# A change to a kernel

A Trainium2 kernel in Tile. Each change is traced through the code before it is run; then its result is given, and at the end why.

## The inputs

From the reference program:

~~~python
D_MODEL = 2048
BATCH = 1
SEQ = 512
DEPTH = 1
D_MIX = D_MODEL
D_CONV = D_MIX // 2
CONV_WIDTH = 3
N_HEADS = 8
HEAD_DIM = 128
D_ATTN = N_HEADS * HEAD_DIM
N_KV_HEADS = 2
GQA_GROUP = N_HEADS // N_KV_HEADS
D_KV = N_KV_HEADS * HEAD_DIM
N_BRANCH = 3
CMP_LEN = 32
CMP_STRIDE = 16
CMP_HIDDEN = 256
SLC_LEN = 64
N_SLC = 16
WINDOW = 512
Q_BLOCK = 128
ROPE_THETA = 10000.0
D_FF = 4 * D_MODEL
EPS = 1e-6
FORCE_BONUS = 1e4
D_IN = 3 * D_CONV + D_ATTN + 2 * N_BRANCH * D_KV + N_BRANCH * N_HEADS
kernel_name = "hybrid_shortconv_nsa_adaln_block"
_drawn_inputs = setup_inputs
def setup_inputs(seed: int = 0) -> dict:
    key = jax.random.key(seed)
    ks = jax.random.split(key, 24)
    f32 = jnp.float32
    def nrm(k, shape, s):
        return jax.random.normal(k, shape, f32) * s
    L = DEPTH
    return {
        "x": nrm(ks[0], (BATCH, SEQ, D_MODEL), 1.0),
        "c": nrm(ks[1], (BATCH, D_MODEL), 1.0),
        "w_ada": nrm(ks[2], (L, D_MODEL, 6 * D_MODEL), 0.5 * D_MODEL ** -0.5),
        "b_ada": nrm(ks[3], (L, 6 * D_MODEL), 0.02),
        "norm1_g": 1.0 + nrm(ks[4], (L, D_MODEL), 0.02),
        "w_in": nrm(ks[5], (L, D_MODEL, D_IN), D_MODEL ** -0.5),
        "conv_w": nrm(ks[6], (L, CONV_WIDTH, D_CONV), CONV_WIDTH ** -0.5),
        "conv_b": nrm(ks[7], (L, D_CONV), 0.02),
        "cmp_pe_k": nrm(ks[8], (L, CMP_LEN, HEAD_DIM), 0.1),
        "cmp_pe_v": nrm(ks[9], (L, CMP_LEN, HEAD_DIM), 0.1),
        "cmp_w1_k": nrm(ks[10], (L, CMP_LEN * HEAD_DIM, CMP_HIDDEN), (CMP_LEN * HEAD_DIM) ** -0.5),
        "cmp_w2_k": nrm(ks[11], (L, CMP_HIDDEN, HEAD_DIM), CMP_HIDDEN ** -0.5),
        "cmp_w1_v": nrm(ks[12], (L, CMP_LEN * HEAD_DIM, CMP_HIDDEN), (CMP_LEN * HEAD_DIM) ** -0.5),
        "cmp_w2_v": nrm(ks[13], (L, CMP_HIDDEN, HEAD_DIM), CMP_HIDDEN ** -0.5),
        "gnorm_conv_g": 1.0 + nrm(ks[14], (L, D_CONV), 0.02),
        "gnorm_attn_g": 1.0 + nrm(ks[15], (L, D_ATTN), 0.02),
        "w_out": nrm(ks[16], (L, D_MIX, D_MODEL), D_MIX ** -0.5),
        "norm2_g": 1.0 + nrm(ks[17], (L, D_MODEL), 0.02),
        "w_ff1": nrm(ks[18], (L, D_MODEL, D_FF), D_MODEL ** -0.5),
        "w_ff2": nrm(ks[19], (L, D_FF, D_MODEL), D_FF ** -0.5),
        "normf_g": 1.0 + nrm(ks[20], (D_MODEL,), 0.02),
    }
def setup_inputs(seed=0):
    import zlib
    import numpy as np
    out = dict(_drawn_inputs(seed))
    spreads = {}
    factors = {'norm1_g': 7.133,
     'conv_b': 191.53,
     'cmp_pe_k': 8.0,
     'cmp_pe_v': 13.234,
     'gnorm_conv_g': 112.316,
     'gnorm_attn_g': 109.901,
     'norm2_g': 18.091,
     'normf_g': 24.011}
    for name, (base, spread) in spreads.items():
        noise = np.random.default_rng([zlib.crc32(name.encode()), seed]).standard_normal(out[name].shape)
        drawn = base * np.exp(spread * noise) if base else spread * noise
        out[name] = __import__('jax').numpy.asarray(drawn.astype(out[name].dtype))
    for name, factor in factors.items():
        out[name] = (out[name] * factor).astype(out[name].dtype)
    return out
~~~

## The kernel

This version passes the check below. Parts that the changes do not touch are left out, as marked.

~~~python
import math
from itertools import cycle
from contextlib import ExitStack
import concourse.bass as bass
import concourse.tile as tile
from concourse import mybir
from concourse._compat import with_exitstack
F32 = mybir.dt.float32
F32R = mybir.dt.float32r
BF16 = mybir.dt.bfloat16
AF = mybir.ActivationFunctionType
OP = mybir.AluOpType
AX = mybir.AxisListType
P = 128
T = 512
D = 2048
NK = D // P
# ... lines 18 to 20 left out
NQ = T // P
# ... lines 22 to 29 left out
SHIFT = 16
VEC_W = 336 + 88
CST_W = 1281 - 1152 + 80
NMAIN = 29
NSIDE = 7
# ... lines 35 to 41 stand in the diff
LATER = 1.3
BURST = 1.0
SPARE = 2.0
# ... lines 45 to 63 stand in the diff
            setattr(self, e, Order.Engine(self, e, getattr(tc.nc, e)))
    class Engine:
        def __init__(self, order, name, real):
            self.order, self.name, self.real = order, name, real
        def __getattr__(self, op):
# ... lines 69 to 72 left out
    def extent(ap):
# ... lines 74 to 80 left out
        size = 0
        while dims and dims[0][0] <= size + 1 and len(dims) > 0:
            s, n = dims.pop(0)
            size += (n - 1) * s
        runs = 1
        for _, n in dims:
            runs *= n
        if runs > 16:
            return ap.name, ((lo, lo + size + sum((n - 1) * s for s, n in dims)),)
# ... lines 90 to 92 left out
        return ap.name, tuple((x, x + size) for x in starts)
# ... lines 94 to 102 left out
        for _, c in list(ap.ap)[1:]:
            n *= c
        return n
    def price(self, eng, op, out, ins, kw):
        n = Order.width(out)
        if "dma" in op:
            return (0.42 if eng == "sync" else 0.55), 0.0
        if eng == "tensor":
            if op == "matmul" and ins[0].name.startswith("ones"):
                return n * 0.0017, 0.2
            if op == "matmul" and ins[0].dtype == F32:
                return max(self.wide[0], n * self.wide[1]) * out.shape[0] / P, 0.2
            return (0.109 if op == "transpose" else max(0.1, n * self.pace)), 0.2
        if eng == "scalar":
            aps = len(ins) - 1
            more = 0.1 if kw.get("accum_out") is not None else 0.0
# ... lines 119 to 121 left out
        if op == "tensor_reduce":
            rows = max(Order.width(x) for x in ins)
# ... lines 124 to 133 left out
    def record(self, eng, op, real, args, kw):
        is_ap = lambda x: hasattr(x, "dep_tracking_offset")
        aps = [(k, v) for k, v in list(enumerate(args)) + list(kw.items()) if is_ap(v)]
        outs = [v for k, v in aps if k in (0, "out", "accum_out")]
        ins = [v for k, v in aps if k not in (0, "out", "accum_out")]
        x = Order.Node()
        x.i, x.eng, x.call = len(self.nodes), eng, (lambda: real(*args, **kw))
        x.cost, x.lag = self.price(eng, op, outs[0], ins, kw)
        x.cost += self.extra
        x.size = outs[0].nbytes() if "dma" in op else 0
        if outs[0].name.startswith("g"):
            x.size *= 1.3
        x.loose, x.preds, x.succs, x.born = self.loose, set(), [], []
        x.lane, x.slack, x.due = self.lane, self.slack, self.due
        read = {ap.name for ap in ins}
        for ap in outs + ins:
# ... lines 150 to 152 left out
            if name not in self.seen:
# ... lines 154 to 157 left out
                elif ap.space != bass.MemoryType.DRAM and name not in read and name not in self.outer:
# ... lines 159 to 161 left out
                    else:
                        ring = self.rings.setdefault(tag, [])
# ... lines 164 to 180 left out
        x.preds.update(self.seen[ap.name][0] for ap in outs + ins
                       if self.seen.get(ap.name) and ap.space != bass.MemoryType.DRAM)
        x.preds.discard(x.i)
        self.nodes.append(x)
    def keep(self, tile):
        self.kept.add(tile.name)
    def emit(self):
        nodes = self.nodes
        t, ideal, fixed, best = 0.0, {}, None, None
        for x in nodes:
# ... lines 191 to 193 left out
            for i in x.preds:
                nodes[i].succs.append(x.i)
        for n in range(self.passes):
# ... lines 197 to 199 left out
            ideal = {x.i: x.begin for x in nodes if x.eng == "tensor" and not x.loose}
            if n % 4 == 3:
                end = total
                for i in sorted(ideal, key=lambda i: -ideal[i]):
                    end -= nodes[i].cost
                    ideal[i] = min(ideal[i], end)
            t = total
            fixed = sorted(ideal, key=lambda i: (ideal[i], i)) if n % 2 == 0 else None
        self.total = best[0], sum(x.cost for x in nodes if x.eng == "tensor"), t
        for begin, i in best[1]:
            nodes[i].begin = begin
        prev = None
        for _, i in sorted(best[1]):
            ins = self.tc.keep_in_program_order(nodes[i].call())
            if nodes[i].born:
                if prev is not None:
                    self.tc.add_manual_dep(
                        ins.ins, prev.ins.name,
                        mybir.DependencyInfo(mybir.DependencyClass.NoSync, mybir.DependencyReason.DATA),
                        reason="slot order")
                prev = ins
    def plan(self, ideal, t, fixed):
        nodes = self.nodes
# ... lines 223 to 227 left out
        mine = sorted((n for x in nodes for n in x.born), key=lambda n: int(n.rsplit("_", 1)[1]))
        rank = {n: k for k, n in enumerate(mine)}
        for x in reversed(nodes):
            move = x.cost + x.lag if not x.size else 2.5 + x.size / Order.RATE
            x.late = min([nodes[s].late - (move if nodes[s].eng != x.eng or x.eng not in ("tensor", "vector") else x.cost)
                          for s in x.succs] + [ideal.get(x.i, t + 10.0 - x.due)])
        free = dict.fromkeys(("tensor", "vector", "scalar", "sync", "gpsimd"), 0.0)
        wire = 0.0
        ready = {e: [] for e in free}
        lanes = {}
        for i in fixed or [x.i for x in nodes if x.eng == "tensor" and not x.loose]:
            lanes.setdefault(0 if fixed else nodes[i].lane, []).append(i)
        for lane in lanes.values():
            lane.reverse()
        slots = sorted([0.0] * (self.count - len(self.outer)))
# ... lines 243 to 245 left out
        for x in nodes:
            x.left, x.ready = len(x.preds), 0.0
# ... lines 248 to 250 left out
        while len(out) < len(nodes):
            best = None
            for e in free:
                c = [(x, 0, None) for x in ready[e]]
                if e == "tensor":
                    c = [(x, -1, None) for x in ready[e]]
                    c += [(nodes[q[-1]], k, q) for k, q in lanes.items() if q and not nodes[q[-1]].left]
                for x, k, q in c:
                    at = max(free[e], x.ready + x.slack, wire - 2.0 if x.size else 0.0)
# ... lines 260 to 264 left out
                    key = (at, k, x.late, x.i)
# ... lines 266 to 270 left out
                q.pop()
            else:
                ready[e].remove(x)
            x.begin = at
            free[e] = at + x.cost
# ... lines 276 to 283 stand in the diff
                    if len(given) < len(mine):
                        given.append(max([end] + given[-1:]))
            for s in x.succs:
                y = nodes[s]
                y.left -= 1
                y.ready = max(y.ready, free[e] if e == y.eng and e in ("tensor", "vector") else end)
# ... lines 290 to 294 left out
def hybrid_layer(ctx: ExitStack, tc: tile.TileContext, a, out):
    nc = tc.nc
    PSUM = bass.MemoryType.PSUM
    consts = ctx.enter_context(tc.tile_pool(name="consts", bufs=1))
    small = ctx.enter_context(tc.tile_pool(name="small", bufs=4))
    mainp = ctx.enter_context(tc.tile_pool(name="mainp", bufs=NMAIN))
    dram = ctx.enter_context(tc.tile_pool(name="dram", bufs=1, space=bass.MemoryType.DRAM))
    front = ExitStack()
    attc = front.enter_context(tc.tile_pool(name="attc", bufs=1))
    stage = front.enter_context(tc.tile_pool(name="stage", bufs=2))
    def slot(dtype=F32, name="m"):
        return mainp.tile([P, SLOT], dtype, name=name, tag="m")
    def pair(dtype=F32, name="m"):
        return slot(dtype, name)[:, :2 * T].rearrange("p (a b) -> p a b", a=2)
# ... lines 309 to 313 left out
    vec = consts.tile([P, VEC_W], F32, name="vec")[:, :V_END]
# ... lines 315 to 318 left out
    def filler(engine, by=None):
        by = ones[:, None, :].to_broadcast([P, NQ, P]) if by is None else by
        cols = fill if len(by.shape) == 3 else fill[:, :by.shape[-1]]
        return engine.matmul(cols, ones, by, start=True, stop=True)
    tc.keep_in_program_order(nc.vector.memset(ones, 1.0))
    tc.keep_in_program_order(nc.vector.memset(eps, EPS))
    tc.keep_in_program_order(nc.scalar.activation(junk, eps, AF.Tanh))
# ... lines 326 to 332 stand in the diff
    accums = cycle([small.tile([P, T], F32, name="sacc", tag="acc2k", bufs=2) for _ in range(2)])
    kslc = [attc.tile([P, 2, 32 + T], F32R, name=f"kslc{g}") for g in range(NG)]
    vcmp = attc.tile([P, NG, 2, P], F32R, name="vcmp")
    causal = attc.tile([P, T], F32, name="causal")
# ... lines 337 to 347 left out
    class lane:
        def __init__(self, n):
            self.n = n
# ... lines 351 to 359 left out
    class floating:
        def __enter__(self):
            order.loose = True
        def __exit__(self, *_):
            order.loose = False
    def weights(src, cols=1024, spare=False, fast=False, stand=0.0):
        raw = next(wraw)[:, :cols]
        order.slack = stand
        nc.sync.dma_start(out=raw, in_=src)
        order.slack = 0.0
        wh, wl = (slot(F32R, name="sw") for _ in range(2)) if spare else next(whl)
# ... lines 371 to 373 left out
        else:
            nc.scalar.activation(wh, raw, AF.Copy)
        nc.vector.tensor_tensor(out=wl, in0=raw, in1=wh.bitcast(F32), op=OP.subtract)
        return wh, wl
    def split(dst, src):
        nc.scalar.activation(dst[:, 0], src, AF.Copy)
# ... lines 380 to 384 left out
    ident = vec[:, V_ID:V_END]
    nc.sync.dma_start(out=vec, in_=a["vec"][:, :V_END])
    ring = [slot(name="wa")[:, :1024] for _ in range(NWA)]
    lead_w = ring[:2]
    for i in range(2):
        nc.sync.dma_start(out=lead_w[i], in_=a["w_ada"][2 * M_SC1 * NK + i])
    cst = attc.tile([P, CST_W], F32, name="cst")[:, :C_END - C_CMASK]
    cmask = cst[:, :C_ROW - C_CMASK].rearrange("p (b n) -> p b n", b=NQ)
    rowv = cst[:, C_ROW - C_CMASK:]
    rot = pair(name="rot")
    cos, sin = rot[:, 0], rot[:, 1]
# ... lines 396 to 401 stand in the diff
    sc = small.tile([P, NK], F32, name="sc", bufs=1)
    nc.vector.tensor_tensor(out=sc, in0=half, in1=vec[:, V_C:V_ID], op=OP.mult)
    nc.scalar.activation(junk, half[:, 0:1], AF.Sqrt)
    first_b = small.tile([P, NK], F32, name="bg", bufs=1)
    nc.vector.scalar_tensor_tensor(out=first_b, in0=vec[:, V_BADA + M_SC1 * NK:V_BADA + M_SC1 * NK + NK], scalar=1.0,
                                   in1=vec[:, V_N1:V_N1 + NK], op0=OP.add, op1=OP.mult)
    part_done = set()
    turn = [2]
# ... lines 410 to 426 stand in the diff
                return
            c = slice(which * NK, which * NK + NK)
            v = late[:, LATE[which]]
            nc.vector.tensor_tensor(out=mod[:, c], in0=v[:, 0], in1=v[:, 1], op=OP.add)
            nc.vector.tensor_tensor(out=mod[:, c], in0=mod[:, c], in1=vec[:, V_BADA + c.start:V_BADA + c.stop],
                                    op=OP.add)
            return
        b = vec[:, V_BADA + n:V_BADA + n + 1]
        if which == M_SC1:
            nc.scalar.activation(acc[0], acc[0], AF.Identity, bias=acc[1])
            nc.scalar.activation(aff[:, k:k + 1], acc[0], AF.Identity, scale=vec[:, V_N1 + k:V_N1 + k + 1],
                                 bias=first_b[:, k:k + 1])
        else:
            nc.scalar.activation(acc[0], acc[0], AF.Identity, bias=acc[1])
            nc.scalar.activation(mod[:, n:n + 1], acc[0], AF.Identity, bias=b)
    def ada_steps(n):
        acc = halves_of(n)
        for i in range(2):
            w = ring[turn[0] % (4 if 0 in part_done else NWA)]
            turn[0] += 1
            order.slack = SLACK if n // NK not in (M_SC1, M_SH1) else 0.0
            nc.sync.dma_start(out=w, in_=a["w_ada"][2 * n + i])
            order.slack = 0.0
            dot(w, i, acc)
            order.slack = 0.0
            if i:
                bias_in(n, acc)
            yield 1.25
    def col(which, k):
        return mod[:, which * NK + k:which * NK + k + 1]
    def row_norm(bank, square, width, dst, t0=0, t1=NQ, slack=0.0, spread=0.0, table=None):
        total = bank()
        order.slack = slack
        for t in range(t0, t1):
            nc.tensor.matmul(total[:, t:t + 1], square[:, t * P:(t + 1) * P], ones[:, 0:1],
                             start=True, stop=True)
            order.slack = 0.0
        return row_bcast(bank, total[:, t0:t1], width, dst[:, t0 * P:t1 * P], spread, table)
    def row_bcast(bank, total, width, dst, spread=0.0, table=None):
        n = total.shape[-1]
        rs = small.tile([P, NQ], F32, name="rs")[:, :n]
        order.extra = TABLE if table is not None else 0.0
        nc.scalar.activation(rs, total, AF.Sqrt, scale=1.0 / width, bias=eps)
        if table is not None:
            nc.scalar.activation(junk, eps, table)
            order.nodes[-1].preds.add(order.nodes[-2].i)
        order.extra = 0.0
        nc.vector.reciprocal(rs, rs)
        ps = bank()
        order.slack = spread
        for t in range(n):
            nc.tensor.matmul(ps[:, t * P:(t + 1) * P], rs[:, t:t + 1].to_broadcast([P, P]), ident,
                             start=True, stop=True)
            order.slack = 0.0
        if dst is not None:
            nc.scalar.activation(dst, ps[:, :n * P], AF.Copy)
        return ps
    def modulate(x, k, which, sh):
        t = temp(name="tmod")[:, :x.shape[-1]]
        nc.scalar.activation(t, x, AF.Identity, scale=aff[:, which * NK + k:which * NK + k + 1],
                                 bias=col(sh, k))
        return t
    def scale_col(which, k, sc, g, n=1):
        nc.vector.scalar_tensor_tensor(out=aff[:, which * NK + k:which * NK + k + n],
                                       in0=mod[:, sc * NK + k:sc * NK + k + n], scalar=1.0,
                                       in1=vec[:, g + k:g + k + n], op0=OP.add, op1=OP.mult)
    side = proj.enter_context(tc.tile_pool(name="side", bufs=NSIDE, reuse_waits="tile"))
    spreads = [bank() for _ in range(4)]
    lead = bank()
    def across(dst, cols, slack=0.0):
        order.slack = slack
        for t in range(cols.shape[-1]):
            nc.tensor.matmul(dst[:, t * P:(t + 1) * P], cols[:, t:t + 1].to_broadcast([P, P]), ident,
                             start=t == 0, stop=True, skip_group_check=True)
            order.slack = 0.0
    for i in range(2):
        across(spreads[i], sc[:, NQ * i:NQ * i + NQ])
    for c in range(NK):
        o = c % 4 * 32
        nc.tensor.matmul(lead[o:o + 32, :P], sc[:, c:c + 1].to_broadcast([P, 32]),
                         lead_w[c // 8][:, c % 8 * P:c % 8 * P + P], start=c < 4, stop=c >= NK - 4)
    row = temp(name="row")[:, :P]
    nc.scalar.activation(row, lead[:, :P], AF.Copy, scale=1.0 / 32)
    across(spreads[2], sc[:, 2 * NQ:3 * NQ])
    nc.tensor.matmul(lead[:, P:P + 1], row, ones[:, 0:1], start=True, stop=True)
# ... lines 512 to 518 stand in the diff
            nc.scalar.activation(cs[i // 2][:, i % 2], spreads[i], AF.Copy)
# ... lines 520 to 526 stand in the diff
    def raw_tokens(k):
        if k % 2 == 0:
            nc.sync.dma_start(out=xs[k // 2], in_=a["xt"][k // 2])
# ... lines 530 to 535 stand in the diff
            nc.scalar.activation(u[:, 0], t, AF.Copy)
        nc.vector.tensor_tensor(out=u[:, 1], in0=t, in1=u[:, 0].bitcast(F32), op=OP.subtract)
        us.append(len(order.nodes) - 1)
    def squares(i):
        if 2 * i >= NU:
# ... lines 541 to 548 stand in the diff
            nc.vector.tensor_tensor(out=norm[0], in0=norm[0], in1=sq, op=OP.add)
    def root(st):
        sq = norm[0]
        nc.vector.tensor_tensor(out=sq[:, 0], in0=sq[:, 0], in1=sq[:, 1], op=OP.add)
        with floating():
            order.slack = ROOM
            for t in range(NQ):
                nc.tensor.matmul(st[:, t:t + 1], sq[:, 0, t * P:(t + 1) * P], ones[:, 0:1], start=t == 0, stop=True,
                                 skip_group_check=True)
                order.slack = 0.0
            rs = small.tile([P, NQ], F32, name="rs")
            nc.scalar.activation(rs, st[:, :NQ], AF.Sqrt, scale=1.0 / D, bias=eps)
            nc.vector.reciprocal(rs, rs)
            across(st, rs, ROOM)
        nc.scalar.activation(rb, st, AF.Copy)
    def tokens(k):
        x = xs[k // 2][:, k % 2]
        order.slack = STAND if k > NU + 1 else 0.0
        nc.vector.tensor_tensor(out=x, in0=x, in1=rb, op=OP.mult)
        order.slack = 0.0
        h = sides[k % NSIDE] if NU <= k < NU + NSIDE else pair(F32R, name="h_m")
        t = modulate(x, k, 0, M_SH1)
        nc.scalar.activation(h[:, 0], t, AF.Copy)
        return k, h, t
    def low(k, h, t):
        nc.vector.tensor_tensor(out=h[:, 1], in0=t, in1=h[:, 0].bitcast(F32), op=OP.subtract)
        hs[k] = h
    wb = small.tile([P, 16], F32, name="wb", bufs=1)
    def shifted():
        while spare[0] is None:
# ... lines 579 to 597 stand in the diff
    def rope(dst, ps):
        t = pair(name="rt")
        nc.vector.tensor_tensor(out=t[:, 0], in0=ps, in1=cos, op=OP.mult)
        yield 0.65
        nc.vector.tensor_tensor(out=t[0:64, 1], in0=ps[64:128], in1=sin[64:128], op=OP.mult)
        yield 0.65
        nc.vector.tensor_tensor(out=t[64:128, 1], in0=ps[0:64], in1=sin[0:64], op=OP.mult)
        yield 0.65
        nc.vector.tensor_tensor(out=dst, in0=t[:, 0], in1=t[:, 1], op=OP.add)
        yield 0.65
    def rope_split(dst, ps, scale):
        t = temp(name="rs2")
        yield from rope(t, ps)
        nc.scalar.activation(dst[:, 0], t, AF.Copy, scale=scale)
        yield 0.0
        nc.vector.scalar_tensor_tensor(out=dst[:, 1], in0=t, scalar=scale, in1=dst[:, 0].bitcast(F32),
                                           op0=OP.mult, op1=OP.subtract)
        yield 0.65
    kc, kwin = [], []
    def keys():
        kk = pair(name="kc")
        kc.extend(kk[:, g] for g in range(NG))
        for g in range(NG):
            yield from rope(kc[g], part[0, g])
        for g in range(NG):
# ... lines 623 to 625 left out
            for a_, b_ in zip(*pairs):
                yield a_ + b_
    def work():
        late = None
        for k in range(NU, NK):
            for w in (M_SC1, M_SH1):
                for n, cost in enumerate(ada_steps(w * NK + k)):
                    yield cost
                    if late is not None and n == 0:
                        low(*late)
                        late = None
                        yield 0.7
            late = tokens(k)
            yield 0.9
        low(*late)
        yield 0.7
        for k in range(NU):
            yield from ada_steps(M_SH1 * NK + k)
        yield from shifted()
        for k in range(NU):
            low(*tokens(k))
            yield 1.3
# ... lines 648 to 654 stand in the diff
    steps.append(("w_conv", 0))
    def blob(s):
        name, k = steps[s]
        return weights(a[name][k], cols=NCV * P if name == "w_cv" else 1024, fast=s == 0)
    raw_tokens(0)
    w = blob(0)
    for _ in ada_steps(M_SC1 * NK + 1):
        pass
    plain = list(range(NK // 2))
    flow = work()
    clock, ready = 0.0, 0.0
    for s, (name, k) in enumerate(steps[:-1]):
# ... lines 667 to 669 left out
        if (grp, k) in begins:
            ps = [bank() for _ in range(width)]
            for n in range(width) if k else ():
                if k == NU:
                    nc.vector.tensor_tensor(out=ps[n], in0=part[grp, n], in1=rb, op=OP.mult)
                elif n % 2:
                    nc.vector.tensor_copy(ps[n], part[grp, n])
                else:
                    nc.scalar.activation(ps[n], part[grp, n], AF.Copy)
            spare[0] = bank() if grp else None
        wh, wl = w
        h = sides[k] if k < NU else hs[k]
# ... lines 682 to 686 left out
        for n in range(width) if s not in BY_PART else ():
            c = slice(n * P, (n + 1) * P)
            mm3(ps[n], wh[:, c], wl[:, c], h[:, 0], h[:, 1], first, k == NK - 1, True)
        ready += 0.7 * width
        if s < NU - 1:
            raw_tokens(s + 1)
            w = blob(s + 1)
            if s + 2 < NU:
                for _ in ada_steps(M_SC1 * NK + s + 2):
                    pass
        else:
            w = blob(s + 1)
            clock += 1.2
            nxt = steps[s + 1][1]
            if s == 2 * NU - 2:
                while plain:
                    squares(plain.pop(0))
# ... lines 704 to 710 stand in the diff
                if (grp, n) not in part:
                    if n % 2 == 0:
                        pp = pair(name="part")
                    part[grp, n] = pp[:, n % 2]
                nc.scalar.activation(part[grp, n], ps[n], AF.Copy)
        while s >= 2 * NU and clock < ready - 1.0:
# ... lines 717 to 722 left out
    while hs[NU - 1] is None:
        next(flow)
    for grp in range(2):
        biased(grp)
    for cost in keys():
        pass
# ... lines 729 to 734 stand in the diff
        return next(others)
    def more_ada(n):
        for _ in range(min(n, len(todo))):
            m = todo.pop(0)
            acc = halves_of(m)
            for i in range(2):
                w = ring[turn[0] % 4]
                turn[0] += 1
                order.slack = SLACK
                nc.sync.dma_start(out=w, in_=a["w_ada"][2 * m + i])
                order.slack = 0.0
# ... lines 746 to 757 left out
    def project(src, tiles):
        ps = bank()
        for half in range(2):
            wh, wl = ahead.pop() if ahead else weights(src(half))
            for j in range(8):
                k = half * 8 + j
                s = slice(j * P, (j + 1) * P)
# ... lines 765 to 769 left out
    nc.sync.dma_start(out=cw2, in_=a["vec"][:, V_END:])
    def compress(srcs):
        parts = []
        for which, src in enumerate(srcs):
            pe = cw2[:, which * 32:which * 32 + 32]
            for hf in range(2):
                t = slot(name="ct")
# ... lines 777 to 786 left out
                yield
        def load(blk):
            both = []
            for which in range(2):
                w = slot(name="sw")[:, :1024]
                nc.sync.dma_start(out=w, in_=a["cmp_w1"][which * 8 + blk])
                both.append((w, len(order.nodes) - 1))
            return both
        ahead = [load(blk) for blk in range(2)]
        yield
        pc = other()
        for blks in ((0,), (1,), (2,), (3,), (4, 5), (6, 7)):
            needs = [i for n in range(len(blks)) for _, i in ahead[n]]
            for blk in blks:
                both = ahead.pop(0)
                for j in range(4):
                    l = blk * 4 + j
                    m = slice((l % 16) * 64, (l % 16) * 64 + 64)
                    for which in range(2):
                        order.slack = BURST if (blk, j, which) == (blks[0], 0, 0) else 0.0
                        nc.tensor.matmul(pc[which * 64:which * 64 + 64, :256], parts[2 * which + l // 16][:, m],
                                         both[which][0][:, j * 256:(j + 1) * 256], start=l == 0, stop=l == 31)
                        if (blk, j, which) == (blks[0], 0, 0):
                            order.nodes[-1].preds.update(needs)
            order.slack = 0.0
            while len(ahead) < 4 and blks[-1] + 1 + len(ahead) < 8 and (blks[0] > 1 or len(ahead) < 2):
                ahead.append(load(blks[-1] + 1 + len(ahead)))
            yield
        hid, tt = temp([P, 256], name="hid"), temp([P, 256], name="htt")
        nc.scalar.activation(hid, pc[:, :256], AF.Copy)
        nc.vector.tensor_tensor(out=tt, in0=hid, in1=hid, op=OP.mult)
        nc.vector.tensor_scalar(tt, tt, 0.044715, 1.0, op0=OP.mult, op1=OP.add)
        nc.vector.tensor_tensor(out=tt, in0=tt, in1=hid, op=OP.mult)
        nc.scalar.activation(tt, tt, AF.Tanh, scale=math.sqrt(2.0 / math.pi))
        nc.vector.tensor_scalar(tt, tt, 1.0, 0.5, op0=OP.add, op1=OP.mult)
        nc.vector.tensor_tensor(out=hid, in0=hid, in1=tt, op=OP.mult)
# ... lines 823 to 826 left out
        nc.scalar.activation(hidt.rearrange("p i n -> p (i n)"), pt[:, :2 * P], AF.Copy)
        yield
# ... lines 829 to 989 left out
    def attention(g, qb):
# ... lines 991 to 997 left out
        for b in (1, 2):
# ... lines 999 to 1003 left out
            for r in range(NR):
# ... lines 1005 to 1011 left out
                nc.vector.tensor_tensor_reduce(out=p[:, :L], in0=s[:, o:w], in1=causal[:, T - L:], scale=-1.0,
                                               scalar=BIG, op0=OP.add, op1=OP.min,
                                               accum_out=nm[:, r:r + 1])
                nc.scalar.activation(p[:, :L], p[:, :L], AF.Exp, bias=nm[:, r:r + 1], scale=-1.0,
                                     accum_out=sm[:, r:r + 1])
# ... lines 1017 to 1077 left out
        st = next(turned)
# ... lines 1079 to 1084 left out
    def attention_norm(q0, q1):
# ... lines 1086 to 1089 left out
        for y in yp:
            nc.vector.tensor_tensor(out=y[:, :, c], in0=y[:, :, c],
                                    in1=ra[:, None, c].to_broadcast([P, 2, c.stop - c.start]), op=OP.mult)
    ya, yp = [], []
    m = 2
    for g in range(NG):
# ... lines 1096 to 1100 left out
        for qb in range(NQ):
# ... lines 1102 to 1124 left out
    nc = order = Order(tc, x1[0].tensor.tag, NMAIN, pace=0.000444)
    order.wide = (0.235, 0.00205)
# ... lines 1127 to 1132 left out
    class Low:
        def __init__(self, t, at, moved):
            self.t, self.at, self.moved = t, at, moved
# ... lines 1136 to 1139 left out
        def parts(self):
            return [slice(0, 7 * P), slice(7 * P, 8 * P)] if self.moved else [slice(0, 8 * P)]
# ... lines 1142 to 1150 left out
    LO, HI = slice(0, HT), slice(HT, T)
    halves = (LO, HI)
    whole = slice(0, T)
# ... lines 1154 to 1162 left out
    def hilo(dst, src, minus=False):
        high, low = dst
        nc.scalar.activation(high, src, AF.Copy, scale=-1.0 if minus else 1.0)
        for c in low.parts() if isinstance(low, Low) else [slice(0, 1024)]:
            x, h = src[:, c], high[:, c].bitcast(F32)
            if minus:
                nc.vector.scalar_tensor_tensor(out=low[:, c], in0=x, scalar=-1.0, in1=h,
                                               op0=OP.mult, op1=OP.subtract)
# ... lines 1171 to 1179 left out
            nc.vector.tensor_tensor(out=sacc[:, c], in0=sacc[:, c], in1=sq, op=OP.add)
    def residual(ps, m, c):
        xm = x1[m // 2][:, m % 2, c]
        nc.vector.scalar_tensor_tensor(out=xm, in0=ps, scalar=col(M_G1, m), in1=xm,
                                       op0=OP.mult, op1=OP.add)
# ... lines 1185 to 1190 stand in the diff
        for i in range(8):
            s = slice(i * P, (i + 1) * P)
            mm3(pm[i], wh[:, s], wl[:, s], mixa[k][:, 0], mixa[k][:, 1], k == 0, k == 7)
    for i in range(8):
        residual(pm[i][:, whole], i, whole)
# ... lines 1196 to 1199 left out
    for i in range(8):
# ... lines 1201 to 1207 left out
        else:
            dst = [slot(F32R, name="kw")[:, :1024] for _ in range(2)]
        kept.append(hilo(dst, raw_blob(a["w_oa2"][i])))
    def late_out(hf):
        ps = [bankf() for _ in range(4)]
        for i in range(8):
            wh, wl = kept[i]
            for k in range(8):
                s = slice(k * P, (k + 1) * P)
# ... lines 1217 to 1227 left out
    def tslot():
        return slot(F32R, name="tk")[:, :4 * HT].rearrange("p (k h t) -> p k h t", k=2, h=2)
    def tsplit(dst, src):
        nc.scalar.activation(dst[:, :, 0], src, AF.Copy)
# ... lines 1232 to 1234 left out
    def normed(kp, hf):
# ... lines 1236 to 1238 left out
        nc.vector.tensor_tensor(out=t, in0=x[:, :, c], in1=r2[:, None, c].to_broadcast([P, 2, HT]),
                                op=OP.mult)
        for u in range(2):
            k = 2 * kp + u
            nc.scalar.activation(x[:, u, c], t[:, u], AF.Identity, scale=aff[:, NK + k:NK + k + 1],
                                 bias=col(M_SH2, k))
    def half_norm(hf, dst):
        with floating():
# ... lines 1247 to 1274 left out
    def operands(raw, n, minus=False):
        def tile(i):
            return hl_tile(n < 6 or n % 7 == i)
# ... lines 1278 to 1281 left out
        yield hilo(tile(0), a11)
        yield hilo(tile(1), s2)
# ... lines 1284 to 1296 left out
    CHAIN = {B1: ("a", True, False), U6: ("b", True, False), T5: ("c", True, False),
# ... lines 1298 to 1423 left out
        nc.scalar.activation(xm, xm, AF.Copy, scale=vec[:, V_NF + m:V_NF + m + 1])
# ... lines 1425 to 1429 left out
    def scale_high(k0, k1, after=None):
# ... lines 1431 to 1440 left out
        def add(n):
            for t in range(2):
                nc.tensor.matmul(total[:, t:t + 1], parts[n][:, t * P:(t + 1) * P], ones[:, 0:1], start=n == t == 0,
                                 stop=n == len(parts) - 1, skip_group_check=True)
# ... lines 1445 to 1481 left out
    def plain(q):
# ... lines 1483 to 1510 left out
    for f in range(8):
# ... lines 1512 to 1518 left out
        for q in range(3 if last else 4):
            raw = [raw_blob(a["w_f2"][4 * f + q, b]) for b in range(4)]
            ps = [{}, {}]
            for i, w in enumerate(operands(raw, 4 * f + q)):
                if f == 0 and q < 3 and i == B2:
                    residual_pairs()
                ch, first, end = CHAIN[i]
                for j in range(2):
# ... lines 1527 to 1532 left out
                    if i == B1:
                        if f == 0:
                            nc.scalar.activation(base[mp], b, AF.Copy)
# ... lines 1536 to 1559 left out
    plain(3)
    order.emit()
    ffn.close()
def _shape_constants(np):
# ... lines 1564 to 1574 left out
    for b in range(NQ):
# ... lines 1576 to 1579 left out
def _layouts(np, x, c, w_ada, b_ada, norm1_g, w_in, conv_w, conv_b, cmp_pe_k, cmp_pe_v, cmp_w1_k,
             cmp_w2_k, cmp_w1_v, cmp_w2_v, gnorm_conv_g, gnorm_attn_g, w_out, norm2_g, w_ff1, w_ff2,
             normf_g):
    def tiles(w):
        k, n = w.shape
        h = k // 1024
        return w.reshape(h, 8, P, n // P, P).transpose(3, 0, 2, 1, 4).reshape(h * n // P, P, 1024)
    def cols(v):
        return v.reshape(-1, P).T
    def quads(w):
        w = w.reshape(-1, 2, 2, P, 1024)
# ... lines 1591 to 1593 left out
    d["xt"] = x[0].T.reshape(NK // 2, 2, P, T).transpose(0, 2, 1, 3)
    d["w_ada"] = w_ada[0].T.reshape(96, P, 2, 1024).transpose(0, 2, 1, 3).reshape(192, P, 1024)
    d["w_ada"][32:34] = w_ada[0][:, NK * P:NK * P + P].reshape(2, 8, P, P).transpose(0, 2, 1, 3).reshape(2, P, 1024)
    d["vec"] = np.concatenate(
        [cols(b_ada), cols(norm1_g), cols(conv_w), cols(conv_b), cols(gnorm_conv_g), cols(gnorm_attn_g),
         cols(norm2_g), cols(normf_g), c[0].reshape(NK, P).T, np.eye(P, dtype=np.float32), cmp_pe_k[0].T, cmp_pe_v[0].T, cmp_w2_k[0][:P], cmp_w2_k[0][P:],
         cmp_w2_v[0][:P], cmp_w2_v[0][P:]], axis=1)
    d["w_kv"] = np.concatenate([w_in[:, 4096:4864], w_in[:, 5120:5376]], axis=1).reshape(NK, P, 1024)
    conv = w_in[:, :3072].reshape(D, 3, 8, P)[:, [1, 2, 0]].transpose(0, 2, 1, 3).reshape(D, 3072)
# ... lines 1603 to 1609 stand in the diff
                          np.zeros((D, 4), np.float32)], axis=1)
          .reshape(4, 4, P, 272).transpose(0, 2, 1, 3).reshape(4, P, BLOB) for g in range(NG)]
    d["w_v"] = np.concatenate(wv)
    d["cmp_w1"] = np.concatenate([w[0].reshape(8, 4, P, 256).transpose(0, 2, 1, 3).reshape(8, P, 1024)
                                  for w in (cmp_w1_k, cmp_w1_v)])
    d["w_oc"] = tiles(w_out[0][:1024])
    d["w_oa"] = w_out[0][1024:, :1024].reshape(8, P, 1024)
    d["w_oa2"] = tiles(w_out[0][1024:, 1024:])
    d["w_f1"] = quads(w_ff1[0].reshape(8, 2, P, 32, 2, P).transpose(3, 4, 1, 2, 0, 5))
    d["w_f2"] = quads(w_ff2[0].reshape(8, 4, 2, P, 4, 2, 2, P).transpose(0, 4, 6, 2, 3, 5, 1, 7))
    return d
OUT_SHAPE = (2, D * T // 2)
def unpack(out):
    import numpy as np
    low = out[0].reshape(2, 2, P, 2, T).transpose(1, 2, 0, 3, 4).reshape(T // 2, D)
    high = out[1].reshape(NK // 2, P, 2, T // 2).transpose(3, 0, 2, 1).reshape(T // 2, D)
    return np.concatenate([low, high]).reshape(1, T, D)
# ... lines 1627 to 1640 left out
~~~

## The check

Each version is built for the chip and then run in the instruction-level simulator with its race detector on. The run must end, and the outputs must be finite and agree with the reference within bounds. A version can fail by a data race, a semaphore race, a deadlock, NaN or inf, wrong values, a read of memory that it has not written, or a refusal by the build. The simulator fills memory that was never written with NaN and refuses most reads of bytes that still belong to an earlier tile. Tile gives a tile its slot at its first write; tiles of one tag take their slots in the order in which the code first writes them, while other ready work may be reordered; a deadlock over slots is found when the kernel is built.

## Change 1, to the kernel above

~~~diff
--- before.py
+++ after.py
@@ -35,7 +35,7 @@
 NWA = 8
 NBANK = 6
 NCV = 7
-NU = 4
+NU = 6
 SLACK = 1.0
 SOON = 10.0
 STAND = 10.0
@@ -45,19 +45,21 @@
 TABLE = 1.28
 ROOM = 1.0
 EARLIER = 30.0
+NGATE = 10
+KEEP = 0.0
 V_BADA, V_N1, V_CW, V_CB, V_GC, V_GA, V_N2, V_NF, V_C, V_ID, V_END = \
     0, 96, 112, 136, 144, 152, 160, 176, 192, 208, 336
 C_COS, C_SIN, C_MASK, C_CMASK, C_ROW, C_END = 0, 512, 1024, 1152, 1280, 1281
 M_SH1, M_SC1, M_G1, M_SH2, M_SC2, M_G2 = range(6)
 class Order:
-    RATE, RUSH = 340e3, 410e3
+    RATE, RUSH = 340e3, 365e3
     class Node:
         __slots__ = ("i", "eng", "call", "cost", "lag", "size", "preds", "succs", "late", "loose", "born",
                      "begin", "ready", "left", "lane", "slack", "due")
-    def __init__(self, tc, tag, count, passes=1, pace=0.000456, rush=0.0):
+    def __init__(self, tc, tag, count, passes=1, pace=0.000456, rush=0.0, rate=RATE):
         self.tc, self.tag, self.count, self.passes = tc, tag, count, passes
         self.lane, self.kept, self.slack, self.wide, self.pace = 0, set(), 0.0, (0.11, 0.00182), pace
-        self.rush = rush
+        self.rush, self.rate = rush, rate
         self.nodes, self.past, self.seen, self.rings = [], {}, {}, {}
         self.outer, self.loose, self.due, self.extra = set(), False, 0.0, 0.0
         for e in ("tensor", "vector", "scalar", "sync", "gpsimd"):
@@ -276,8 +278,8 @@
             end = at + x.cost + x.lag
             if x.size:
                 wire = max(wire, at + 1.5)
-                wire += x.size / (Order.RUSH if wire < self.rush else Order.RATE)
-                end = wire + (2.8 if wire < self.rush else 2.3 if e == "gpsimd" else 0.7)
+                wire += x.size / (Order.RUSH if wire < self.rush else self.rate)
+                end = wire + (2.2 if wire < self.rush else 2.3 if e == "gpsimd" else 0.7)
             for n in ends.get(x.i, ()):
                 users[n] -= 1
                 if not users[n] and (n in rank or n in self.outer) and n not in self.kept:
@@ -326,7 +328,7 @@
     for _ in range(2):
         tc.keep_in_program_order(filler(nc.tensor))
     xs = [pair(name="x2") for _ in range(NK // 2)]
-    nc = order = Order(tc, xs[0].tensor.tag, NMAIN, passes=16, pace=0.000444, rush=40.0)
+    nc = order = Order(tc, xs[0].tensor.tag, NMAIN, passes=16, pace=0.000444, rush=40.0, rate=325e3)
     order.wide = (0.225, 0.00178)
     ts = [small.tile([P, T], F32, name="t", tag="t", bufs=5) for _ in range(5)]
     scr, temps = ts[0].bitcast(BF16), cycle(ts[1:])
@@ -396,6 +398,7 @@
     mod = consts.tile([P, 96], F32, name="mod")
     aff = consts.tile([P, 2 * NK], F32, name="aff")
     cs = [pair(name="cs") for _ in range(2)]
+    csd = [dram.tile([P, 2, T], F32, name=f"csd{i}") for i in range(2)]
     half = small.tile([P, 72], F32, name="half", bufs=1)[:, :NK]
     nc.scalar.activation(half, vec[:, V_C:V_ID], AF.Tanh, scale=0.5)
     nc.vector.tensor_scalar(half, half, 1.0, 0.5, op0=OP.add, op1=OP.mult)
@@ -410,17 +413,21 @@
     def dot(w, i, acc):
         nc.vector.scalar_tensor_tensor(out=scr, in0=w, scalar=1.0, in1=cs[i].rearrange("p a b -> p (a b)"),
                                        op0=OP.mult, op1=OP.mult, accum_out=acc[i])
-    late = attc.tile([P, 4, 2, NK], F32, name="late")
-    LATE = {M_G1: 0, M_SC2: 1, M_SH2: 2, M_G2: 3}
+    late = attc.tile([P, 3, 2, NK], F32, name="late")
+    LATE = {M_G1: 0, M_SC2: 1, M_SH2: 2}
     counted = dict.fromkeys(LATE, 0)
     def halves_of(n):
         which, k = divmod(n, NK)
+        if which == M_G2:
+            return [mod[:, m:m + 1] for m in (n, M_SC1 * NK + k)]
         if which not in LATE:
             acc = next(accs)
             return [acc[:, i:i + 1] for i in range(2)]
         return [late[:, LATE[which], i, k:k + 1] for i in range(2)]
     def bias_in(n, acc):
         which, k = divmod(n, NK)
+        if which == M_G2:
+            return
         if which in LATE:
             counted[which] += 1
             if counted[which] < NK:
@@ -512,7 +519,7 @@
     nc.scalar.activation(aff[:, 0:1], lead[:, P:P + 1], AF.Identity, scale=vec[:, V_N1:V_N1 + 1],
                          bias=first_b[:, 0:1])
     across(spreads[3], sc[:, 3 * NQ:])
-    for i in range(NQ):
+    for i in range(NQ - 1):
         if i % 2 == 0:
             nc.vector.tensor_copy(cs[i // 2][:, i % 2], spreads[i])
         else:
@@ -520,7 +527,7 @@
     hs, us = [None] * NK, []
     part = {}
     todo = [M_G1 * NK + k for k in range(NK)] + [w * NK + k for k in range(NK) for w in (M_SC2, M_SH2)] \
-        + [M_G2 * NK + k for k in range(NK)]
+        + [M_G2 * NK + k for k in range(NK - NGATE)]
     rb = accum("rb")
     sides = [side.tile([P, 2, T], F32R, name="h") for _ in range(NSIDE)]
     norm, spare = [None], [None]
@@ -530,6 +537,9 @@
         x, u = xs[k // 2][:, k % 2], sides[k]
         if k < 2:
             nc.scalar.activation(u[:, 0], x, AF.Copy, scale=aff[:, k:k + 1])
+        if k == 0:
+            nc.scalar.activation(cs[1][:, 1], spreads[3], AF.Copy)
+            order.nodes[-1].preds.add(len(order.nodes) - 2)
         t = temp(name="tmod")
         nc.scalar.activation(t, x, AF.Copy, scale=aff[:, k:k + 1])
         if k > 1:
@@ -541,8 +551,7 @@
             nc.sync.dma_start(out=xs[i], in_=a["xt"][i])
         sq = pair(name="sq2")
         nc.scalar.activation(sq, xs[i], AF.Square)
-        if i < 2:
-            order.nodes[-1].preds.add(us[i + 1])
+        order.nodes[-1].preds.add(us[min(i + 4, len(us) - 1)])
         if norm[0] is None:
             norm[0] = sq
         else:
@@ -579,19 +588,20 @@
             yield 0.1
         st = spare[0]
         br = pair(name="br").rearrange("p a b -> p (a b)")[:, :NU * P]
-        with floating():
-            across(st, mod[:, M_SH1 * NK:M_SH1 * NK + NU], SPARE)
-        nc.scalar.activation(br, st[:, :NU * P], AF.Copy)
+        for k in range(0, NU, NQ):
+            n = min(NQ, NU - k)
+            with floating():
+                across(st, mod[:, M_SH1 * NK + k:M_SH1 * NK + k + n], SPARE)
+            nc.scalar.activation(br[:, k * P:(k + n) * P], st[:, :n * P], AF.Copy)
         for n in range(8 + NCV):
-            if n % 2 == 0:
-                w = ring[turn[0] % NWA]
-                turn[0] += 1
-                order.slack = SLACK
-                nc.sync.dma_start(out=w[:, :2 * NU * P], in_=a["w_t"][n // 2])
-                order.slack = 0.0
-            nc.vector.scalar_tensor_tensor(out=scr[:, :NU * P], in0=w[:, n % 2 * NU * P:(n % 2 + 1) * NU * P], scalar=1.0,
+            w = ring[turn[0] % NWA][:, :NU * P]
+            turn[0] += 1
+            order.slack = SLACK
+            nc.sync.dma_start(out=w, in_=a["w_t"][n])
+            order.slack = 0.0
+            nc.vector.scalar_tensor_tensor(out=scr[:, :NU * P], in0=w, scalar=1.0,
                                            in1=br, op0=OP.mult, op1=OP.mult, accum_out=wb[:, n:n + 1])
-            yield 0.6
+            yield 0.15 * NU
     def biased(grp):
         for n in range((8, NCV)[grp]):
             nc.scalar.activation(part[grp, n], part[grp, n], AF.Identity, bias=wb[:, 8 * grp + n:8 * grp + n + 1])
@@ -648,7 +658,7 @@
         while todo:
             yield from ada_steps(todo.pop(0))
     BY_PART = (0, 1, 2, 3)
-    stretches = [(0, 0, NU), (1, 0, NU), (0, NU, 7), (1, NU, 10), (0, 7, NK), (1, 10, NK)]
+    stretches = [(0, 0, NU), (1, 0, NU), (0, NU, 8), (1, NU, 10), (0, 8, NK), (1, 10, NK)]
     steps = [(("w_kv", "w_cv")[grp], k) for grp, k0, k1 in stretches for k in range(k0, k1)]
     begins = {(grp, k0) for grp, k0, _ in stretches}
     finals = {(grp, k1 - 1) for grp, _, k1 in stretches}
@@ -704,7 +714,7 @@
                 root(spare[0])
             while s + 1 >= 2 * NU and hs[nxt] is None and steps[s + 1][0] != "w_conv":
                 clock += next(flow)
-        if s > 1 and plain:
+        if s > 4 and plain:
             squares(plain.pop(0))
         if last:
             for n in range(width):
@@ -729,6 +739,10 @@
     part_done.add(0)
     while turn[0] % 2:
         next(flow)
+    for i in range(2):
+        order.slack = KEEP
+        nc.gpsimd.dma_start(out=csd[i], in_=cs[i])
+        order.slack = 0.0
     both = [next(banks) for _ in range(8)]
     banks, others = cycle(both[:NBANK]), cycle(both[NBANK:])
     def other():
@@ -1185,6 +1199,25 @@
         square_into(sacc, xm, c, m == 0)
     x1d = [dram.tile([P, 2, T], F32, name=f"x1d{i}") for i in range(NK // 2)]
     sacc = accum()
+    def gates_left():
+        again = [slot(name="cs")[:, :1024] for _ in range(2)]
+        for i in range(2):
+            nc.sync.dma_start(out=again[i], in_=csd[i].rearrange("p a b -> p (a b)"))
+        wide = [slot(name="wa")[:, :1024] for _ in range(4)]
+        for k in range(NK - NGATE, NK):
+            n = M_G2 * NK + k
+            for i in range(2):
+                w = wide[2 * (k % 2) + i]
+                order.slack = SLACK
+                nc.sync.dma_start(out=w, in_=a["w_ada"][2 * n + i])
+                order.slack = 0.0
+                nc.vector.scalar_tensor_tensor(out=w, in0=w, scalar=1.0, in1=again[i], op0=OP.mult, op1=OP.mult,
+                                               accum_out=halves_of(n)[i])
+        c = slice(M_G2 * NK, M_G2 * NK + NK)
+        v = mod[:, M_SC1 * NK:M_SC1 * NK + NK]
+        nc.vector.tensor_tensor(out=mod[:, c], in0=mod[:, c], in1=v, op=OP.add)
+        nc.vector.tensor_tensor(out=mod[:, c], in0=mod[:, c], in1=vec[:, V_BADA + c.start:V_BADA + c.stop], op=OP.add)
+    gates_left()
     pm = [bankf() for _ in range(8)]
     for k in range(8):
         wh, wl = oa[k] if k < 2 else hilo(hl_tile(), raw_blob(a["w_oa"][k]))
@@ -1603,7 +1636,7 @@
     d["w_cv"] = conv[:, :NCV * P].reshape(NK, P, NCV * P)
     d["w_conv"] = tiles(conv[:, NCV * P:])
     lead = np.concatenate([d["w_kv"][:NU], d["w_cv"][:NU], np.zeros((NU, P, (16 - 8 - NCV) * P), np.float32)], axis=2)
-    d["w_t"] = lead.reshape(NU, P, 8, 2, P).transpose(2, 4, 3, 0, 1).reshape(8, P, 2 * NU * P)
+    d["w_t"] = lead.reshape(NU, P, 16, P).transpose(2, 3, 0, 1).reshape(16, P, NU * P)
     d["w_q"] = w_in[:, 3072:4096].reshape(8, 2, P, 2, 512).transpose(3, 0, 2, 1, 4).reshape(16, P, 1024)
     wv = [np.concatenate([w_in[:, 4864 + P * g:4864 + P * g + P], w_in[:, 5376 + P * g:5376 + P * g + P],
                           w_in[:, 5632 + 12 * g:5632 + 12 * g + 12],
~~~

### Trace

1. The hunks, in order.
 - `NU` goes 4→6; `NGATE=10` and `KEEP` are new.
 - `RUSH`, `rate` and the wire constants alter only the planner's model.
 - `csd`: two DRAM tiles.
 - `late` shrinks to three groups; M_G2 halves go to `mod[:, n]` and `mod[:, M_SC1*NK+k]`.
 - The copy of `spreads[3]` moves into `raw_tokens(0)`.
 - `todo` keeps only 6 M_G2 columns.
 - `squares` gets a new predecessor and starts at `s > 4`.
 - `shifted` builds `br` in two pieces and loads one `w_t` blob per `n`, with one `turn` step each.
 - `stretches` changes its cuts.
 - `cs` is saved to `csd` by gpsimd DMAs.
 - `gates_left` is new: 2+4 slots of tag m.
 - `w_t` gets a new layout.

2. `w_t`. `lead` is 6 × 128 × (1024+896+128) = 6 × 128 × 2048. The reshape gives (6,128,16,128), and transpose(2,3,0,1) gives (16, column, k, row), then (16,128,768). `shifted` reads `a["w_t"][n]`, n = 0..14, into `ring[...][:, :768]`. Shapes agree. `br` is [P,768] of a 1024-wide pair, and `scr` is a 512-word fp32 tile viewed as 1024 bf16, so 768 fits.

3. `br` pieces. k=0: four columns of M_SH1 spread into `st[:, :512]`, copied to `br[:, 0:512]`. k=4: two columns into `st[:, :256]`, copied to `br[:, 512:768]`. The second `across` reuses the bank after the first copy reads it, a WAR on one tile that Tile orders with semaphores. Layout k-major, row-minor matches `w_t`. This closes.

4. `spreads[3]`. Does anything read `cs[1][:, 1]` before it is written? `raw_tokens(0)` writes it, and the first `dot` on `cs[1]` comes in `ada_steps(M_SC1*NK+1)`, called after `raw_tokens(0)` and `blob(0)`. The added predecessor `len(order.nodes) - 2` is the node just before it, no cycle. ScalarE may read PSUM. Closed.

5. `squares`. `us` has 6 entries after `raw_tokens(5)` at s=4. `squares(0)` runs at s=5 with `us[4]`, then `squares(1)` with `us[5]`; at s=10 the rest are drained before `root`. Loads are issued for i≥3 only, since `2*i >= 6`; xs[0..2] came from `raw_tokens`. Each square precedes the in-place scaling in `tokens`. Closed.

6. `sides`. k=6 takes sides[6], k=7 takes sides[0], k=12 takes sides[5]. sides[0..5] are last read at s=6..11, whose matmuls are recorded before `flow` starts at s=11. k=13,14,15 and 0..5 take 9 slots, as NK − NSIDE did before. Closed.

7. M_G2. M_SC1's `bias_in` writes `aff`, not `mod`, so the M_SC1 columns of `mod` are free for second halves in the printed code. Columns k=0..5 come from `todo`, k=6..15 from `gates_left`; the closing two adds cover all 16. `again` reads `csd`, written by the gpsimd DMAs; those carry no cast, and Tile tracks the DRAM tile. The new VectorE operands are fp32 SBUF with distinct accumulator columns.

8. Slots in `gates_left`: six, released by VectorE work that needs only DMAs. How many outer tiles occupy the 29 slots there depends on left-out lines; the printed code shows no cycle.

9. `turn`. `turn = [2]` at the start. Each `ada_steps` call adds 1 per half, 2 in all. Old `shifted`: loads at n=0,2,...,14, so 8 steps, an even number. New `shifted`: a step at every n in 0..14, so 15 steps, odd. Who depends on the parity? The line after the steps:
 `while turn[0] % 2: next(flow)`.

10. By hand, old version. Columns begin at even `turn`. If `flow` is suspended after half 0, `turn` is odd; `next(flow)` runs half 1 and `bias_in`, `turn` becomes even, and the loop stops on a finished column.

11. By hand, new version. `while hs[NU - 1] is None: next(flow)` guarantees that `low(*tokens(5))` has run, hence all 15 loads. Before `shifted`, `turn` = 2 + 2·(finished columns), even; after it, odd. From there a column begins at odd `turn`; after half 0 `turn` is even; after half 1 it is odd again.
 - If `flow` stands at the yield after `tokens(5)` or between columns: `turn` odd, one `next(flow)` pops or continues into the next column, runs half 0, `turn` even, exit.
 - If it stands after half 0: `turn` even, the loop does not run.
 - If it stands after half 1: `turn` odd, one `next` starts the next column's half 0, exit.
 In all three the exit is with half 1 and `bias_in` of one column outstanding.

12. Is the column finished elsewhere? `more_ada` does `m = todo.pop(0)`, and the pending column was already popped by `todo.pop(0)` in `work`, so it is not visited again. The printed code after the loop never calls `next(flow)`. Left-out lines could resume it, but the alignment loop would have no purpose if they did.

13. Consequence, column M_G1, k=0 as the example. `late[:, 0, 1, 0]` is never written. `counted[M_G1]` gets 15 increments, since `bias_in` is skipped once, so `if counted[which] < NK: return` returns every time. The adds into `mod[:, c]` never run, and all 16 columns of M_G1 stay unwritten. `residual` reads `col(M_G1, m)` as the scalar for x1. `mod` is a constants tile with other columns written; the simulator's fill is NaN. A column in M_SC2 or M_SH2 would fail likewise through `aff` or `col(M_SH2, k)`.

14. Could it appear as another class? The read is not of another tile's bytes; NaN enters x1 and then the output. No race or wait cycle precedes it in the printed lines. The remaining doubt is whether unseen code resumes `flow` or steps `turn`, and whether the read is reported as unwritten memory. The forecast is that the odd count of loads strands half a modulation column, and NaN reaches the residual.

Verdict before the run: it produces NaN or inf (chance of passing: 14 in 100).

### Result

The version read memory that it had not written, or went out of bounds.

~~~text
RuntimeError: Attempt to read data for sbuf tensor mod_130 (id: 48) accessed memory that's uninitialized
~~~

## Trying a fix

Steps 9 to 13 found it: the 15 loads in `shifted` strand a column's half 1 and `bias_in`. The message's `mod_130` is tile `mod`; 130 and id 48 are tool labels. Its group's adds never run. Rounding `turn` up after the loads restores even column starts.

~~~diff
--- before.py
+++ after.py
@@ -603,4 +603,5 @@
                                            in1=br, op0=OP.mult, op1=OP.mult, accum_out=wb[:, n:n + 1])
             yield 0.15 * NU
+        turn[0] += turn[0] % 2
     def biased(grp):
         for n in range((8, NCV)[grp]):
~~~

The 15 steps become 16, so every later column starts at an even `turn`, and the alignment loop ends only on a finished column. One ring position is skipped, which adds no tile and leaves no read without its own load. The remaining risk lies in what the first fault hid: the slots of `gates_left`, or M_G2 sums that rest on left-out lines. The patch should pass. Chance of passing: 82 in 100.

The patched version passed the check.

The run confirms that rounding `turn` up after the loads is enough; it names no stranded column and was not made on a chip. The patch cures the fault and gives up only one ring position: the 15 loads and `gates_left` stay. "Its group's adds never run" holds only for a group in `LATE`; for M_G2 `bias_in` returns at once, and the adds in `gates_left` would run and read the column of `mod` that half 1 never wrote. The printed lines leave open which column was stranded.

## Why change 1 failed

The rule comes from the code: `while turn[0] % 2: next(flow)` ends on a finished column only while columns begin at even `turn`, since each column adds 1 to `turn` per half; a popped column is not visited again by `more_ada`. Before the change the 8 load steps in `shifted` kept that parity. That every column read must be written comes from the message. By the code a chip would be harmed too: the modulation values are never computed, so stale bytes would be used. Not run on a chip.

The trace in hindsight. The trace found the true cause, but its forecast of NaN reaching the output was wrong: the run was refused at the read. Steps 9 to 11 decided it.

Step 14 is false at "NaN enters x1 and then the output", and the forecast at "NaN reaches the residual": the simulator refused the read of unwritten `mod` bytes, so no NaN was reported.

Step 12 rested on left-out lines, that nothing there resumes `flow`; the result and the one-line repair bear that out. Step 13 took M_G1 as an example; the message does not name the column. Step 8 left the slot count open; the patched version, with the same six slots, settles it for the build. No second fault showed in the patched version.

To carry over. When a change alters how often a shared counter such as `turn` advances, recount its parity at every later test that uses it, here the `turn[0] % 2` loop that decides where a half-run generator is left.
